# A change to a kernel

A Trainium2 kernel in raw Bass. Each change is traced through the code before it is run; then its result is given, and at the end why.

## The inputs

From the reference program:

~~~python
D_MODEL = 1024
BATCH = 1
SEQ = 256
DEPTH = 2
DEC_BATCH = 8
DEC_SEQ = 8
PAST_LEN = 1024
PAGE_SIZE = 128
N_EVEN = (DEPTH + 1) // 2
N_ODD = DEPTH // 2
D_A = D_MODEL // 2
DH_A = 64
H_A = D_A // DH_A
R_DECAY = 64
R_ICLR = 64
R_GATE = 128
A_PROJ = 3 * D_A + R_DECAY + R_ICLR + R_GATE
GN_EPS = 64e-5
D_B = D_MODEL // 2
H_B = 4
C_B = D_B // H_B
CHUNK = 128
D_C = D_MODEL // 2
H_C = 8
DH_C = D_C // H_C
CONV_W = 4
LRU_C = 8.0
D_D = D_MODEL // 2
H_D = 8
DH_D = D_D // H_D
DILATED = ((128, 1), (512, 4), (2048, 16))
WINDOW_MAX = 2048
ATT_BLOCK = 128
N_BUCKETS = 32
BUCKET_MAX_DIST = WINDOW_MAX
NEG_BIG = -1e30
N_GROUPS = 4
EXP_PER_GROUP = 4
N_EXPERTS = N_GROUPS * EXP_PER_GROUP
TOP_K_INNER = 2
D_EXPERT = 512
NORM_EPS = 1e-6
kernel_name = 'hybrid_rwkv7_gmlp_rglru_dilated_hmoe_step'
~~~

The reference program's inputs, by name, type and shape:

~~~text
x_prompt: float32 [1, 256, 1024]
x_sample: float32 [8, 8, 1024]
state_wkv: float32 [1, 8, 8, 64, 64]
state_shift: float32 [1, 8, 1792]
state_conv: float32 [1, 8, 3, 512]
state_rglru: float32 [1, 8, 512]
cache_k: float32 [1, 8, 1024, 8, 64]
cache_v: float32 [1, 8, 1024, 8, 64]
norm_mix: float32 [2, 1024]
norm_ffn: float32 [2, 1024]
norm_final: float32 [1024]
w_in_even: float32 [1, 1024, 2816]
w_out_even: float32 [1, 1024, 1024]
shift_mu: float32 [1, 1792]
decay_w0: float32 [1, 512]
decay_up: float32 [1, 64, 512]
iclr_a0: float32 [1, 512]
iclr_up: float32 [1, 64, 512]
gate_up: float32 [1, 128, 512]
key_k: float32 [1, 512]
key_a: float32 [1, 512]
bonus_r_k: float32 [1, 8, 64]
lnx_g: float32 [1, 512]
lnx_b: float32 [1, 512]
sgu_norm_g: float32 [1, 512]
sgu_norm_b: float32 [1, 512]
sgu_w: float32 [1, 4, 128, 128]
sgu_b: float32 [1, 4, 128]
w_in_odd: float32 [1, 1024, 2560]
w_out_odd: float32 [1, 1024, 1024]
conv_w: float32 [1, 4, 512]
conv_b: float32 [1, 512]
rgate_w: float32 [1, 8, 64, 64]
rgate_b: float32 [1, 512]
igate_w: float32 [1, 8, 64, 64]
igate_b: float32 [1, 512]
lru_lambda: float32 [1, 512]
rel_bias: float32 [32, 8]
router_group_w: float32 [2, 1024, 4]
router_group_b: float32 [2, 4]
router_expert_w: float32 [2, 1024, 16]
router_expert_b: float32 [2, 16]
exp_w_gate: float32 [2, 16, 1024, 512]
exp_w_up: float32 [2, 16, 1024, 512]
exp_w_down: float32 [2, 16, 512, 1024]
~~~

## The kernel

This version passes the check below. Parts that the changes do not touch are left out, as marked.

~~~python
from collections import namedtuple
from contextlib import ExitStack
import concourse.bass as bass
from concourse import mybir
F32 = mybir.dt.float32
F32R = mybir.dt.float32r
ALU = mybir.AluOpType
ACT = mybir.ActivationFunctionType
AX = mybir.AxisListType.X
P = 128
D = 1024
KT = D // P
# ... lines 13 to 16 left out
HT = 4
A_TILES = 14
NE = 16
# ... lines 20 to 28 left out
MOE_CHUNKS = NE * EXPERT_CHUNKS
# ... lines 30 to 33 left out
AT_MOE0 = AT_OUT0 + OUT_CHUNKS
AT_IN1 = AT_MOE0 + MOE_CHUNKS
AT_OUT1 = AT_IN1 + IN1_CHUNKS
AT_MOE1 = AT_OUT1 + OUT_CHUNKS
STREAM = AT_MOE1 + MOE_CHUNKS
W_RING, RAW_RING = 2, 3
MOE_W_RING, MOE_RAW_RING = 4, 6
PHASES = (AT_IN0, AT_OUT0, AT_MOE0, AT_IN1, AT_OUT1, AT_MOE1)
# ... lines 42 to 50 left out
    at, out = 0, {}
# ... lines 52 to 55 left out
def counted(*names):
    return {name: i + 1 for i, name in enumerate(names)}
# ... lines 58 to 85 left out
PCOL, NPARAM = columns(PARAMS)
CCOL, NCONST = columns(CONSTS)
def phase(c):
    return max(at for at in PHASES if at <= c)
def in_moe(c):
    return phase(c) in (AT_MOE0, AT_MOE1)
RAW_FIRST = {AT_OUT0: 2, AT_OUT1: 2}
W_FIRST = {AT_MOE0: 2, AT_MOE1: 2}
RAW_SLOT = [(c - phase(c) + RAW_FIRST.get(phase(c), 0)) % (MOE_RAW_RING if in_moe(c) else RAW_RING) for c in range(STREAM)]
W_SLOT = [(c - phase(c) + W_FIRST.get(phase(c), 0)) % (MOE_W_RING if in_moe(c) else W_RING) for c in range(STREAM)]
W_SLOT[AT_IN1] = MOE_W_RING
def last_in_slot(slots, c):
# ... lines 98 to 104 stand in the diff
    return tiles_through(c - 1) + i + 1
EXPERT_TILES = 24
def decoder_layers(nc, ins, outs, stop=None):
    with ExitStack() as ctx:
# ... lines 109 to 111 left out
        def S(name):
            if name not in made:
                made[name] = ctx.enter_context(nc.semaphore(name))
            return made[name]
# ... lines 116 to 123 left out
        small = sb("small", [P, 380])
        ARENA = 22144
        ARENA_AT = 229344 - 4 * ARENA
        def overlay(name, at, shape, dt):
            return nc.alloc_sbuf_tensor_at(name, shape, dt, offset=ARENA_AT + 4 * at)
        arena = overlay("arena", 0, [P, ARENA], F32)
        H32_AT = 16512 + 4 * KT * T
        h32_r = nc.alloc_sbuf_tensor_at("h32_r", [P, KT * T], F32R, offset=H32_AT)
        LOW = 16896
        raw = overlay("raw", -LOW, [P, RAW_RING, CHUNK_ELEMS], F32)
        w_hi = overlay("w_hi", 6144 - LOW, [P, W_RING, CHUNK_ELEMS], F32R)
        w_lo = overlay("w_lo", 10240 - LOW, [P, W_RING, CHUNK_ELEMS], F32R)
        hid_hi = overlay("hid_hi", 14336 - LOW, [P, HT, T], F32R)
        hid_lo = overlay("hid_lo", 15616 - LOW, [P, HT, T], F32R)
        gu = overlay("gu", 14336 - LOW, [P, HT, T], F32)[:, :, :]
        sbias = overlay("sbias", 15616 - LOW, [P, HT, T], F32)[:, :, :]
        hi_more = overlay("hi_more", 5760, [P, MOE_W_RING - W_RING, CHUNK_ELEMS], F32R)
        lo_more = overlay("lo_more", 9856, [P, MOE_W_RING - W_RING, CHUNK_ELEMS], F32R)
        raw_more = overlay("raw_more", 13952, [P, MOE_RAW_RING - RAW_RING, CHUNK_ELEMS], F32)
        w_first = overlay("w_first", 0, [P, 2, CHUNK_ELEMS], F32R)
        y_parts = overlay("y_parts", 20096, [P, 2, D], F32R)
        ps = ctx.enter_context(nc.psum_tensor("ps", [P, 8, 512], F32))
# ... lines 146 to 167 left out
        lt = small[:, 0:60].rearrange("p (a b) -> p a b", a=3)
        ra = small[:, 60:120].rearrange("p (a b) -> p a b", a=3)
        rb = small[:, 120:180].rearrange("p (a b) -> p a b", a=3)
        rc = small[:, 180:240].rearrange("p (a b) -> p a b", a=3)
        rs = small[:, 288:324].rearrange("p (a b) -> p a b", a=12)
        eps_norm = small[:, 324:325]
        eps_gn = small[:, 325:326]
# ... lines 175 to 188 left out
        w_space = overlay("w_space", 6144 - LOW, [P, 8192], F32)
        def heads_of(at, n=64, low=False):
            v = w_space[:, at:at + 8 * n] if low else arena[:, at:at + 8 * n]
            return v.rearrange("p (s t) -> p s t", s=8)
        def work_set(at, low=False):
# ... lines 194 to 208 left out
        w_end = small[:, 330:378].rearrange("p (a b) -> p a b", a=HT)
# ... lines 210 to 212 left out
        roots, rinv = small[:, 60:87], small[:, 87:114]
        gn_root, gn_rinv = small[:, 114:138], small[:, 138:162]
        mu_left, key_left, zero = small[:, 162:176], small[:, 176:180], small[:, 326:327]
        gates_rstd = state_flat[:, 192:243].rearrange("p (a b) -> p a b", a=3)
        gates_tok, rstd_tok = gates_rstd[:, :, 0:16], gates_rstd[:, :, 16:17]
        sums_sq = state_flat[:, 243:249].rearrange("p (h a) -> p h a", h=2)
        rms_base, rms_root = state_flat[:, 249:252], state_flat[:, 252:255]
        hot_r = overlay("hot", 5696, [P, 12], F32R)
# ... lines 221 to 223 left out
        def next_reads(eng, ins_):
            steps[0] += 1
            ins_.then_inc(S("vector_step"), 1)
            eng.wait_ge(S("vector_step"), steps[0])
# ... lines 228 to 242 left out
        def split_hi(eng, c):
            if c >= STREAM:
                return
            eng.wait_ge(S(f"raw_loaded{RAW_SLOT[c]}"), 16 * RAW_LOADS[c])
            if W_LAST[c] is not None:
                eng.wait_ge(S("tile_done"), tiles_through(W_LAST[c]))
            eng.activation(hi_slot(W_SLOT[c]), raw_chunk(c), ACT.Copy).then_inc(S("w_hi_made"), 1)
        def split_lo(eng, c):
            if c >= STREAM:
                return
            eng.wait_ge(S("w_hi_made"), c + 1)
            eng.tensor_tensor(lo_slot(W_SLOT[c]), raw_chunk(c), hi_slot(W_SLOT[c]), ALU.subtract).then_inc(S("w_lo_made"), 1)
        def tile_product(eng, bank, slot, m, x_hi, x_lo, follow=False):
            hi, lo = (v(slot).rearrange("p (m k n) -> p m k n", m=2, k=KT) for v in (hi_slot, lo_slot))
            for k in range(KT):
                if follow and k % 4 == 0:
                    eng.wait_ge(S("norm_lo"), k // 4 + 1)
                eng.matmul(ps[:, bank, 0:T], hi[:, m, k, :], x_hi[:, k, :], start=(k == 0), stop=False)
                eng.matmul(ps[:, bank, 0:T], hi[:, m, k, :], x_lo[:, k, :], start=False, stop=False)
                mm = eng.matmul(ps[:, bank, 0:T], lo[:, m, k, :], x_hi[:, k, :], start=False, stop=(k == KT - 1))
# ... lines 263 to 265 left out
        def norm_act(eng, i, split, ready=None, between=None):
            for q in range(4):
                if ready is not None:
                    eng.wait_ge(S(ready[0]), ready[1] + 2 * q + 2)
                eng.activation(squares(i)[:, 2 * q:2 * q + 2, :], xt[:, 2 * q:2 * q + 2, :], ACT.Square).then_inc(S("norm_sq"), 1)
# ... lines 271 to 275 left out
        def norm_root(eng, i):
            eng.wait_ge(S("norm_ms"), i + 1)
            eng.activation(s_root, ps[:, 2 if i == 2 else 0, 0:T], ACT.Sqrt, bias=eps_norm, scale=1.0 / D).then_inc(S("norm_root"), 1)
# ... lines 279 to 288 left out
        def norm_dve(eng, i, weight, split):
            eng.wait_ge(S("norm_root"), i + 1)
            eng.reciprocal(s_rstd, s_root).then_inc(S("norm_rstd"), 1)
# ... lines 292 to 301 left out
        def half_product(eng, bank, slot, m, x_hi, x_lo, k0, start, stop):
            hi, lo = (v(slot).rearrange("p (k n) -> p k n", k=4) for v in (hi_slot, lo_slot))
            cols = slice(P * m, P * m + P)
            for k in range(4):
                eng.matmul(ps[:, bank, 0:T], hi[:, k, cols], x_hi[:, k0 + k, :], start=(start and k == 0), stop=False)
                eng.matmul(ps[:, bank, 0:T], hi[:, k, cols], x_lo[:, k0 + k, :], start=False, stop=False)
                mm = eng.matmul(ps[:, bank, 0:T], lo[:, k, cols], x_hi[:, k0 + k, :], start=False, stop=(stop and k == 3))
            return mm
        def dense_products(eng, at):
            def chunk_ready(c, it):
                eng.wait_ge(S("w_lo_made"), c + 1 + (0 if it is None else EXPERT_CHUNKS * it))
            def gate(c, e, it=None):
                more = 0 if it is None else HT * it
                for half in range(2):
                    chunk_ready(c + half, it)
                    for m in range(HT):
                        if e and half == 0:
                            eng.wait_ge(S("silu_made"), HT * (e - 1) + m + 1 + more)
# ... lines 320 to 342 left out
        def front_pe(eng, layer, i):
            first, second = HALF_BANKS[layer]
            taken = S(f"out{layer}_taken")
            def turn_tokens(half, tile_, ks):
                a, b = TOKEN_TILES[tile_]
# ... lines 348 to 362 left out
            elif i == HT + 1:
                eng.wait_ge(taken, HT + 1)
                logits(HT)
                bias = params[0:20, PCOL[f"router_b{layer}"][0]:][:, 0:1]
                eng.matmul(ps[:, second[0], 64:84], bias.broadcast_to((20, P)), ident[0:20, 0:20], start=True, stop=True)
# ... lines 368 to 374 left out
            else:
                eng.wait_ge(taken, HT + 3)
                for n in range(3):
                    turn_tokens(1, n, (2,))
                logits(HT + 2)
                eng.wait_ge(taken, KT)
# ... lines 381 to 387 stand in the diff
                    eng.matmul(ps[:, second[2], 0:T], h_hi[:, 0, 0:P], h_hi[:, 0, :], start=True, stop=True)
            filler(3)
            eng.wait_ge(S("logits_sb"), layer + 1)
            for i, (a, b) in enumerate(TOKEN_TILES):
                mm = eng.transpose(ps[0:b - a, second[0], 20 * i:20 * i + 20], logits_ch[:, a:b], ident[0:20, 0:20])
            mm.then_inc(S("logits_tok"), 1)
            filler(20)
            eng.wait_ge(S("hot_made"), layer + 1)
            rank = ps[:, second[1], :]
            eng.matmul(rank[:, 0:8], tri_r, hot_r[:, 0:8], start=True, stop=False, skip_group_check=True)
            eng.matmul(rank[0:64, 8:12], tri_r[0:64, 0:64], hot_r[0:64, 8:12], start=False, stop=False, skip_group_check=True)
            for i, (a, b) in enumerate(TOKEN_TILES):
                n = 3 - i
                mm = eng.matmul(rank[:, 4 * i + 4:16].rearrange("p (a b) -> p a b", a=n), ones_r[0:b - a, :],
                                hot_r[0:b - a, 4 * i:4 * i + 4].unsqueeze(1).broadcast_to((b - a, n, 4)), start=False, stop=(i == 2), skip_group_check=True)
            mm.then_inc(S("placed"), 1)
# ... lines 404 to 411 stand in the diff
            norm_pe(eng, ni)
            for q in range(2):
                eng.wait_ge(S("norm_lo"), 2 * ni + q + 1)
            gate(at, e0)
            up(at + 2, e0)
            eng.wait_ge(S("gates_tok"), layer + 1)
            eng.wait_ge(S("silu_made"), HT * e0 + HT)
            for i, (a, b) in enumerate(((0, 128), (128, 256), (256, 320))):
# ... lines 420 to 428 left out
            with eng.Fori(0, NE - 1) as it:
                gate(at + 4, e0 + 1, it)
                down(at + 6, e0, it)
                up(at + 8, e0 + 1, it)
            down(at + MOE_CHUNKS - 2, e0 + NE - 1)
# ... lines 434 to 440 left out
        def moe_act(eng, layer, at):
            first, second = HALF_BANKS[layer]
            if layer:
                tensor_did(eng, "s_out3")
                eng.activation(small[:, 327:328], eps_norm, ACT.Sqrt)
# ... lines 446 to 450 left out
            def squared(n):
                a, b = TOKEN_TILES[n % 3]
                eng.wait_ge(S("x_turned"), 6 * layer + n + 1)
                eng.activation(tok_lo[n // 3][0:b - a, n % 3, :], ps[0:b - a, first[n % 3], :], ACT.Square, accum_out=sums_sq[0:b - a, n // 3, n % 3:n % 3 + 1])\
                   .then_inc(S("squared"), 1)
            def high(n):
                a, b = TOKEN_TILES[n % 3]
                eng.activation(tok_hi[0:b - a, n % 3, 512 * (n // 3):512 * (n // 3) + 512], ps[0:b - a, first[n % 3], :], ACT.Copy).then_inc(S("tok_high"), 1)
            eng.wait_ge(S("sums_set"), layer + 1)
            for n in range(3):
                squared(n)
# ... lines 462 to 470 left out
            for n in range(3, 6):
                squared(n)
            eng.wait_ge(S("rms_base"), layer + 1)
            for i, (a, b) in enumerate(TOKEN_TILES):
                eng.wait_ge(S("squared"), 6 * layer + 4 + i)
                eng.activation(rms_root[0:b - a, i:i + 1], sums_sq[0:b - a, 1, i:i + 1], ACT.Sqrt, bias=rms_base[0:b - a, i:i + 1], scale=1.0 / D)\
                   .then_inc(S("rms_root"), 1)
# ... lines 478 to 489 left out
        def dense_split_hi(eng, at, c, it=None):
# ... lines 491 to 494 left out
        def dense_split_lo(eng, at, c, it=None):
# ... lines 496 to 498 left out
        def dense_act(eng, layer, at):
            ni, e0 = 1 + 2 * layer, NE * layer
# ... lines 501 to 503 left out
            def silu(e, it=None):
                if e:
                    eng.wait_ge(S("hid_lo_made"), e + (0 if it is None else it))
                for m in range(HT):
                    eng.wait_ge(S("tile_done"), tile(at + 1 if it is None else at + 5, m) + (0 if it is None else EXPERT_TILES * it))
                    eng.activation(hid[:, m, :], ps[:, m, 0:T], ACT.Silu).then_inc(S("silu_made"), 1)
                    if m % 2:
                        dense_split_hi(eng, at, (at + (2 if e == e0 else 6)) + m // 2, it)
# ... lines 512 to 514 left out
            silu(e0)
# ... lines 516 to 522 left out
            hidden(e0)
            with eng.Fori(0, NE - 1) as it:
                silu(e0 + 1, it)
                for c in range(8, 12):
                    dense_split_hi(eng, at, at + c, it)
                hidden(e0 + 1, it)
            if layer == 0:
                eng.wait_ge(S("gated"), NE)
                split_hi(eng, AT_IN1)
            for name, n in (("route_kept", 4), ("x_hi_made", 8), ("y_hi_kept", 8)):
                eng.sem_inc(S(name), n)
        def front_dve(eng, layer, at, i):
# ... lines 535 to 540 left out
            elif i == HT + 1:
                for n in range(3):
                    token_low(eng, layer, n)
                eng.wait_ge(S("squared"), 6 * layer + 3)
                eng.tensor_scalar(rms_base, sums_sq[:, 0, :], 1.0 / D, 1e-6, ALU.mult, ALU.add).then_inc(S("rms_base"), 1)
            elif i == HT + 2:
                split_lo(eng, at + 1)
        def token_low(eng, layer, n):
            a, b = TOKEN_TILES[n % 3]
# ... lines 550 to 553 left out
        def moe_dve(eng, layer, at):
# ... lines 555 to 561 left out
            eng.wait_ge(S("rms_root"), 3 * layer + 3)
            next_reads(eng, eng.reciprocal(rstd_tok, rms_root.unsqueeze(2)))
            raw_tok, bias = ps[:, second[0], 0:60].rearrange("p (a b) -> p a b", a=3), ps[:, second[0], 64:84]
            eng.tensor_tensor(lt[:, 0:2, :], raw_tok[:, 0:2, :], rstd_tok[:, 0:2, :].broadcast_to((P, 2, 20)), ALU.mult)
            next_reads(eng, eng.tensor_tensor(lt[0:64, 2, :], raw_tok[0:64, 2, :], rstd_tok[0:64, 2, :].broadcast_to((64, 20)), ALU.mult))
            eng.tensor_tensor(lt[:, 0:2, :], lt[:, 0:2, :], bias.unsqueeze(1).broadcast_to((P, 2, 20)), ALU.add)
            next_reads(eng, eng.tensor_tensor(lt[0:64, 2, :], lt[0:64, 2, :], bias[0:64], ALU.add))
# ... lines 569 to 583 left out
            for i, (a, b) in enumerate(TOKEN_TILES):
# ... lines 585 to 619 left out
        def expert_gates(eng, layer):
# ... lines 621 to 628 left out
            next_reads(eng, eng.reciprocal(r[9], r[9]))
# ... lines 630 to 633 left out
        def dense_dve(eng, layer, at):
            ni, e0 = 1 + 2 * layer, NE * layer
# ... lines 636 to 639 left out
            def gated(e, it=None):
                at_e = T * (e - e0) + (0 if it is None else T * it)
                g = gate_all[:, bass.ds(at_e, T)] if it is not None else gate_all[:, at_e:at_e + T]
                eng.wait_ge(S("silu_made"), HT * (e + 1) + (0 if it is None else HT * it))
# ... lines 644 to 652 left out
            def add_down(e, it=None, c=None):
                done = "down_added" if it is not None else "final_added"
                for m in range(2 * HT):
                    more = 0 if it is None else 2 * HT * it
                    eng.wait_ge(S("tile_done"), tile(at + MOE_CHUNKS - 2 if it is None else at + 6, m) + (0 if it is None else EXPERT_TILES * it))
                    if e > e0 or it is not None:
# ... lines 659 to 667 left out
            gated(e0)
            hidden(e0)
            with eng.Fori(0, NE - 1) as it:
                dense_split_lo(eng, at, at + 6, it)
                dense_split_lo(eng, at, at + 7, it)
                gated(e0 + 1, it)
                add_down(e0, it, at + 8)
                dense_split_lo(eng, at, at + 10, it)
                dense_split_lo(eng, at, at + 11, it)
                hidden(e0 + 1, it)
            add_down(e0 + NE - 1)
            if layer == 0:
                split_lo(eng, AT_IN1)
# ... lines 681 to 686 left out
        TOKEN_TILES = ((0, 128), (128, 256), (256, 320))
        flag = small[:, 378:379].bitcast(mybir.dt.int32)
        tok_hi = overlay("tok_hi", 0, [P, 3, D], F32R)
        tok_lo = [overlay("tok_lo0", 14336 - LOW, [P, 3, 512], F32R), overlay("tok_lo1", 20096, [P, 3, 512], F32R)]
        select_r = overlay("select_r", 3072, [P, 3, 4 * P], F32R)
        select = select_r[:, :, :].bitcast(F32).rearrange("p i (g s) -> p i g s", g=4)
        places = take(4608, P)
        sum_ops = overlay("sum_ops", 4736, [P, 2 * P], F32R)
# ... lines 695 to 701 left out
        x_more.append(overlay("x_last", 4736, [P, 512], F32R)[:, :])
        x_hi, x_lo = ([v[:, :, :].rearrange("p a b -> p (a b)")[:, 512 * k:512 * k + 512] for k in range(5)] + x_more[3 * n:3 * n + 3]
                      for n, v in enumerate((h_hi, h_lo)))
        h_tok_hid = hid[:, :, :].rearrange("p a b -> p (a b)")[:, 0:512]
        ht_hi, ht_lo = (v[:, :, :].rearrange("p a b -> p (a b)")[:, 0:512].rearrange("p (k n) -> p k n", k=HT) for v in (hid_hi, hid_lo))
        GATE_BANK, UP_BANK, TURN_BANK, DOWN_BANK, MOVE_BANK = 0, 1, 2, 3, 5
        ROUTE_BANK = (1, 5, 6, 7)
        SCATTERED = ((), (0, 1, 2), (3, 4, 5), (6, 7))
        FINAL_BANK = ((5, 6), (7, 0), (1, 2))
        final_w, y_rows = overlay("final_w", 0, [P, D], F32)[:, :], overlay("y_rows", D, [P, 3, D], F32)[:, :, :]
        def turn_rows(eng, i, n, stop=False):
            a, b = TOKEN_TILES[i]
            for k in range(HT):
                mm = eng.matmul(ps[0:b - a, FINAL_BANK[i][n], P * k:P * k + P], xt[:, HT * n + k, a:b], ident, start=(k == 0),
# ... lines 716 to 719 left out
        def sorted_pe(eng, layer, at):
            e0 = NE * layer
            def product(c, q, bank, between=None):
                slots = slice(P * q, P * q + P)
                for n in range(2):
                    eng.wait_ge(S("x_lo_made"), KT * layer + 4 * n + 4)
                    eng.wait_ge(S("w_lo_made"), c + n + 1)
                    hi, lo = (v(W_SLOT[c + n]).rearrange("p (k n) -> p k n", k=4) for v in (hi_slot, lo_slot))
                    out = ps[:, bank, :]
                    for k in range(4):
                        xh, xl = x_hi[4 * n + k][:, slots], x_lo[4 * n + k][:, slots]
# ... lines 731 to 736 left out
            def turn(e):
                eng.wait_ge(S("hid_made"), e0 + e + 1)
                if e0 + e:
                    eng.wait_ge(S("hid_lo_made"), e0 + e)
# ... lines 741 to 743 left out
            def down(c, e, between=None):
                eng.wait_ge(S("hid_lo_made"), e0 + e + 1)
                for n in range(2):
# ... lines 747 to 749 left out
                    hi, lo = (v(W_SLOT[c + n]).rearrange("p (k n) -> p k n", k=4) for v in (hi_slot, lo_slot))
# ... lines 751 to 758 left out
            def gather():
                def part(k, i):
                    a, b = TOKEN_TILES[i]
                    cols = slice(P * k, P * k + P)
                    eng.matmul(ps[:, k, :], tok_hi[0:b - a, i, cols], select_r[0:b - a, i, :], start=(i == 0), stop=False)
# ... lines 764 to 774 left out
            def scatter(q, ks):
                for k in ks:
# ... lines 777 to 779 left out
                    elif k >= 3:
                        eng.wait_ge(S("down_added"), 2 * HT * e0 + 32 * q + 4 * (k - 2))
# ... lines 782 to 784 left out
            def place_rows(g):
                bank = ROUTE_BANK[g]
                eng.wait_ge(S("x_lo_made"), KT * layer + bank + 1)
                eng.wait_ge(S("gates_tok"), layer + 1)
                for i, (a, b) in enumerate(TOKEN_TILES):
                    eng.transpose(ps[:, bank, a:b], select[0:b - a, i, g, :], ident[0:b - a, 0:b - a])
# ... lines 791 to 796 stand in the diff
                q, i = e // 4, e % 4
                c = expert_chunk(at, e)
                if e0 + e:
                    eng.wait_ge(S("silu_made"), HT * (e0 + e))
                product(c, q, GATE_BANK, (lambda: turn(e - 1)) if e else None)
                if e:
                    down(c + 2, e - 1)
                if e0 + e:
                    eng.wait_ge(S("hid_made"), e0 + e)
                if e == 0:
                    eng.wait_ge(S("route_kept"), 4 * layer + 1)
                product(c + (4 if e else 2), q, UP_BANK, (lambda: place_rows(e + 1)) if e < 3 else None)
# ... lines 809 to 815 stand in the diff
            else:
                eng.wait_ge(S("down_added"), 2 * HT * e0 + 96)
                for i, n in ((0, 0), (0, 1), (1, 0)):
                    turn_rows(eng, i, n)
# ... lines 820 to 823 left out
                for n in range(2):
                    eng.wait_ge(S("y_kept"), 2 * (4 * layer + 3) + n + 1)
                    cols = slice(512 * n, 512 * n + 512)
                    for i, (a, b) in enumerate(TOKEN_TILES):
                        out = ps[0:b - a, FINAL_BANK[i][n], :]
                        eng.matmul(out, slot_rows[3][:, a:b], y_hi[:, cols], start=False, stop=False, skip_group_check=True)
                        eng.matmul(out, slot_rows[3][:, a:b], y_lo[:, cols], start=False, stop=True, skip_group_check=True).then_inc(S("rows_done"), 1)
            for name, n in (("norm_ms", 1), ("gates_back", 1), ("gate_bc", NE)):
                eng.sem_inc(S(name), n)
        def sorted_act(eng, layer, at):
            e0 = NE * layer
            def hid_split(e):
                eng.wait_ge(S("hid_turned"), e0 + e + 1)
# ... lines 837 to 843 left out
            def gathered_hi(k):
                eng.wait_ge(S("gathered"), KT * layer + k + 1)
                eng.activation(x_hi[k], ps[:, k, :], ACT.Identity, bias=zero, scale=par(f"norm_ffn{layer}", k)).then_inc(S("x_hi_made"), 1)
# ... lines 847 to 859 left out
            for e in range(NE):
# ... lines 861 to 871 left out
                eng.activation(h_tok_hid, ps[:, GATE_BANK, :], ACT.Silu, scale=slot_gates[:, q, NE:NE + 1]).then_inc(S("silu_made"), HT)
# ... lines 873 to 879 left out
                for n in todo[4:]:
                    split_hi(eng, n)
                if e < 3:
                    route_kept(e + 1)
# ... lines 884 to 889 stand in the diff
                eng.sem_inc(S(name), n)
        def sorted_dve(eng, layer, at):
            e0 = NE * layer
            def hid_split(e):
                eng.wait_ge(S("hid_hi_made"), e0 + e + 1)
# ... lines 895 to 903 left out
            def y_keep_lo(q, half):
                eng.wait_ge(S("y_hi_kept"), 2 * (4 * layer + q) + half + 1)
                cols = slice(512 * half, 512 * half + 512)
                eng.tensor_tensor(y_lo[:, cols], ps[:, DOWN_BANK + half, :], y_hi[:, cols], ALU.subtract).then_inc(S("y_kept"), 1)
            def gathered_lo(k):
                eng.wait_ge(S("x_hi_made"), KT * layer + k + 1)
                eng.scalar_tensor_tensor(x_lo[k], ps[:, k, :], par(f"norm_ffn{layer}", k), x_hi[k], ALU.mult, ALU.subtract).then_inc(S("x_lo_made"), 1)
# ... lines 911 to 915 left out
            eng.tensor_tensor(gates_tok, gates_tok, rstd_tok.broadcast_to((P, 3, 16)), ALU.mult).then_inc(S("gates_tok"), 1)
# ... lines 917 to 920 left out
            for e in range(NE):
# ... lines 922 to 938 left out
                if e == NE - 1 and layer == 0:
                    split_lo(eng, AT_IN1)
                if i == 0:
                    eng.wait_ge(S("route_kept"), 4 * layer + q + 1)
                eng.wait_ge(S("silu_made"), HT * (e0 + e + 1))
# ... lines 944 to 950 left out
            if layer == 0:
                add(3, range(KT))
            else:
                eng.sem_inc(S("final_added"), KT)
# ... lines 955 to 983 stand in the diff
                if i % 2 == 0:
                    eng.wait_ge(S("w_lo_made"), c + 1)
                if i >= 8:
                    eng.wait_ge(S(f"{n}_taken"), i - 7)
                mm = tile_product(eng, i % 8, W_SLOT[c], i % 2, h_hi, h_lo)
                mm.then_inc(S("tile_done"), 1)
        def out_proj_act(eng, at, done=0):
            for c in range(done, OUT_CHUNKS):
                split_hi(eng, at + c)
        def out_proj_dve(eng, n, at, done=0):
            for c in range(done, 2):
                split_lo(eng, at + c)
            for i in range(KT):
# ... lines 997 to 1000 left out
                front_dve(eng, 1, AT_MOE1, i)
# ... lines 1002 to 1009 left out
        def mix0_act(eng):
            eng.wait_ge(S("constants_set"), 2)
            for q in range(4):
                eng.wait_ge(S(f"x_loaded{q // 2}"), 16)
                eng.activation(squares(0)[:, 2 * q:2 * q + 2, :], xt[:, 2 * q:2 * q + 2, :], ACT.Square).then_inc(S("norm_sq"), 1)
# ... lines 1015 to 1026 left out
            def sgu_squares():
                eng.wait_ge(S("mix0_vector"), MIX0_VECTOR["sgu_centred"])
                eng.activation(sq_gv, gv, ACT.Square).then_inc(S("sgu_sq"), 1)
            def decay():
                for j in range(HT):
                    eng.wait_ge(S("lora_done"), j + 1)
                    eng.activation(s1[:, j, :], ps[:, 4 + j, 0:T], ACT.Sigmoid, bias=par("decay_w0", j)).then_inc(S("decay_sig"), 1)
            def iclr():
                for j in range(HT):
                    eng.wait_ge(S("lora_done"), HT + j + 1)
                    eng.activation(s4[:, j, :], ps[:, 4 + j, 0:T], ACT.Sigmoid, bias=par("iclr_a0", j)).then_inc(S("iclr_made"), 1)
            def key_squares():
                for j in range(HT):
                    eng.wait_ge(S("shift_mixed"), K_MIXED - HT + j + 1)
                    eng.activation(s6[:, j, :], K_T[:, j, :], ACT.Square, scale=par("key_k", j)).then_inc(S("kk_sq"), 1)
            def key_factor():
                eng.wait_ge(S("iclr_made"), HT)
                for j in range(HT):
                    eng.activation(s5[:, j, :], s4[:, j, :], ACT.Identity, bias=key_left[:, j:j + 1], scale=par("key_a", j)).then_inc(S("key_factor"), 1)
            def roots_made():
                eng.wait_ge(S("mix0_vector"), MIX0_VECTOR["roots_in"])
                eng.activation(roots, roots, ACT.Sqrt).then_inc(S("roots_made"), 1)
            def decays(i):
                eng.wait_ge(S("mix0_vector"), MIX0_VECTOR["log_prev"])
                to, src, scale = ((s3, s2, -0.6065306597126334), (s1, s1, -0.6065306597126334), (s2, s2, 0.6065306597126334))[i]
                eng.activation(to, src, ACT.Exp, scale=scale).then_inc(S("decays_made"), 1)
            def vn_shifted():
                eng.wait_ge(S("mix0_vector"), MIX0_VECTOR["vn_scaled"])
                for j in range(HT):
                    eng.activation(gv[:, j, :], gv[:, j, :], ACT.Identity, bias=par("sgu_b", j)).then_inc(S("vn_made"), 1)
# ... lines 1057 to 1066 left out
            for n, i in enumerate(IN0_ORDER):
                eng.wait_ge(S("tile_done"), tile(AT_IN0, n))
                out = ps[:, IN0_BANK[n], 0:T]
                if i < A_TILES:
                    eng.activation(shift_out[:, i, :], ps[:, IN0_BANK[n], TP - 1:T:NS], ACT.Copy)
                    eng.activation(xs[:, i, :], out, ACT.Identity, bias=zero, scale=mu_left[:, i:i + 1]).then_inc(S("in0_taken"), 1)
# ... lines 1073 to 1105 left out
            eng.activation(gn_root, ps[:, 0, 0:24], ACT.Sqrt, bias=eps_gn, scale=1.0 / 64).then_inc(S("gn_root"), 1)
            for n, name in enumerate(("ya_first", "ya_made")):
                eng.wait_ge(S("mix0_vector"), MIX0_VECTOR[name])
                eng.activation(h_hi[:, 2 * n:2 * n + 2, :], s1[:, 2 * n:2 * n + 2, :], ACT.Copy).then_inc(S("ya_hi"), 1)
        def mix0_dve(eng):
            eng.memset(small[:, 0:60], 0.0).then_inc(S("constants_set"), 1)
            eng.memset(zero, 0.0)
            eng.memset(eps_norm, 1e-6)
# ... lines 1114 to 1148 left out
            def roots_turned():
                eng.wait_ge(S("roots_made"), 1)
                eng.reciprocal(rinv, roots).then_inc(S("mix0_vector"), 1)
# ... lines 1152 to 1188 left out
            for n, i in enumerate(IN0_ORDER):
# ... lines 1190 to 1229 left out
            eng.reciprocal(gn_rinv, gn_root).then_inc(S("mix0_vector"), 1)
# ... lines 1231 to 1267 left out
        def mix0_pe(eng):
            def warm(n):
                for _ in range(n):
                    eng.matmul(ps[:, 4, 0:T], hid_hi[:, 0, 0:P], hid_hi[:, 0, :], start=True, stop=True)
# ... lines 1272 to 1333 left out
            for n, i in enumerate(IN0_ORDER):
# ... lines 1335 to 1341 left out
                tile_product(eng, IN0_BANK[n], W_SLOT[c], n % 2, h_hi, h_lo, n == 0).then_inc(S("tile_done"), 1)
# ... lines 1343 to 1649 left out
        def wkv_act(eng):
# ... lines 1651 to 1707 left out
            for b in range(NB):
                eng.activation(qv[0:TS, :, b, :].rearrange("p (j w) v -> p w j v", w=2), SET_S.e2[0:TS].rearrange("p (w j) v -> p w j v", w=2),
                               ACT.Identity, bias=zero[0:TS], scale=const("own_batch", TS)[:, b:b + 1]).then_inc(S("qe_made"), 1)
# ... lines 1711 to 1897 left out
        def load_kv(eng, n):
# ... lines 1899 to 1901 left out
            eng.dma_start(kv_slots[n % KV_RING], ins[f"{what}_{('far', 'near')[half]}"][b]).then_inc(S(f"kv_loaded{n % KV_RING}"), 16)
# ... lines 1903 to 1910 left out
        def mix1_act(eng):
            eng.activation(small[:, 327:328], eps_norm, ACT.Sqrt)
            for k in range(KT):
                eng.wait_ge(S("final_added"), k + 1)
                eng.activation(h_hi[:, k, :], xt[:, k, :], ACT.Identity, bias=zero, scale=par("norm_mix1", k)).then_inc(S("raw_hi"), 1)
            for q in range(4):
                eng.activation(squares(2)[:, 2 * q:2 * q + 2, :], xt[:, 2 * q:2 * q + 2, :], ACT.Square).then_inc(S("norm_sq"), 1)
# ... lines 1918 to 1922 left out
            eng.activation(lam[:, 1, :], lam[:, 1, :], ACT.Exp, scale=-1.0).then_inc(S("mix1_scalar"), 1)
# ... lines 1924 to 1928 left out
            def gate_out(j):
                tensor_did(eng, f"gate{j}")
                src = ps[:, UNIT_BANK[UNIT["gate", j]], 0:T]
                if j < HT:
                    eng.activation(lru_a[:, j, :], src, ACT.Sigmoid, bias=par("rgate_b", j)).then_inc(S("gate_taken"), 1)
                else:
                    eng.activation(lru_i[j - HT], src, ACT.Sigmoid, bias=par("igate_b", j - HT)).then_inc(S("gate_taken"), 1)
# ... lines 1936 to 1992 left out
            eng.activation(lru_m, lru_a, ACT.Tanh, scale=-1.0).then_inc(S("mix1_scalar"), 1)
# ... lines 1994 to 1999 left out
            eng.activation(lru_m, lru_m, ACT.Sqrt).then_inc(S("mix1_scalar"), 1)
# ... lines 2001 to 2014 left out
        def mix1_dve(eng):
# ... lines 2016 to 2027 left out
            eng.reciprocal(s_rstd, s_root).then_inc(S("norm_rstd"), 1)
            eng.wait_ge(S("norm_rstd"), 3)
            def tile_out(t):
                eng.wait_ge(S("tile_done"), tile(AT_IN1, max(t, 1)))
# ... lines 2032 to 2113 left out
            def prompt_norm(h):
                r = h % 2
                scalar_did(eng, f"p_exp{h}")
                next_reads(eng, eng.reciprocal(stat_p[:, r, 2, :], stat_p[:, r, 1, :]))
# ... lines 2118 to 2175 left out
            split_lo(eng, AT_IN1 + 5)
# ... lines 2177 to 2183 left out
            for t in range(8, V_DONE):
                tile_out(t)
                if t % 2:
                    split_lo(eng, AT_IN1 + t // 2 + 2)
# ... lines 2188 to 2196 left out
            split_lo(eng, AT_IN1 + 8)
# ... lines 2198 to 2209 left out
            split_lo(eng, AT_IN1 + 9)
# ... lines 2211 to 2249 left out
            for n, cols in enumerate((slice(0, TP), slice(TP, T))):
# ... lines 2251 to 2253 left out
                eng.tensor_tensor(h_lo[:, 4:8, cols], q1[:, :, cols], h_hi[:, 4:8, cols], ALU.subtract).then_inc(S("y_lo"), 1)
        def mix1_pe(eng):
            def warm(n):
                for _ in range(n):
                    eng.matmul(ps[:, 0, 0:T], w_first[:, 0, 0:P], w_first[:, 0, 0:T], start=True, stop=True)
# ... lines 2259 to 2262 left out
            def first_tiles():
                hi, lo = (v(W_SLOT[AT_IN1]).rearrange("p (m k n) -> p m k n", m=2, k=KT) for v in (hi_slot, lo_slot))
# ... lines 2265 to 2272 left out
            def in1_tile(t):
                c = AT_IN1 + t // 2
                eng.wait_ge(S("w_lo_made"), c + 1)
                bank = bank_free(UNIT["tile", t])
                tile_product(eng, bank, W_SLOT[c], t % 2, h_hi, h_lo).then_inc(S("tile_done"), 1)
# ... lines 2278 to 2282 left out
            def v1_turn():
                eng.wait_ge(S("in1_taken"), V_DONE)
                for i, (a, b) in enumerate(((0, 128), (128, 256), (256, 320))):
# ... lines 2286 to 2362 left out
            def sample_out(p):
                vector_did(eng, f"s_masked{p}")
                for j in range(HT):
                    mm = eng.matmul(ps[:, FAR_BANK, 16 * j:16 * j + 16], o_masked[:, P * (j % 2):P * (j % 2) + P],
                                    const("same_query")[:, 16 * (j // 2):16 * (j // 2) + 16], start=True, stop=True)
# ... lines 2368 to 2374 stand in the diff
                in1_tile(t)
            in1_tile(12)
            v1_turn()
            prompt_scores(0)
# ... lines 2379 to 2436 left out
        def out1_rows(eng, i, ks, start, stop):
            c = AT_OUT1 + i // 2
            eng.wait_ge(S("w_lo_made"), c + 1)
            hi, lo = (v(W_SLOT[c]).rearrange("p (m k n) -> p m k n", m=2, k=KT) for v in (hi_slot, lo_slot))
# ... lines 2441 to 2453 left out
        def _(eng):
# ... lines 2455 to 2467 left out
            for c in range(RAW_RING, AT_MOE0 + RAW_RING):
# ... lines 2469 to 2471 left out
            for c in range(AT_MOE0 + RAW_RING, AT_IN1 + RAW_RING):
                load_chunk(eng, c)
            eng.wait_ge(S("tile_done"), tiles_through(AT_IN1 - 1))
            eng.wait_ge(S("w_lo_made"), AT_IN1)
# ... lines 2476 to 2483 left out
            for c in range(AT_IN1 + RAW_RING, AT_OUT1):
# ... lines 2485 to 2494 left out
            for c in range(AT_OUT1 + RAW_RING, AT_MOE1 + RAW_RING):
                load_chunk(eng, c)
            eng.wait_ge(S("out1_taken"), 1)
            for c in range(AT_MOE1 + RAW_RING, STREAM):
                load_chunk(eng, c)
            for name, n in (("gathered", 2 * KT), ("route_kept", 8), ("gated", 2 * NE)):
# ... lines 2501 to 2507 stand in the diff
        def _(eng):
            mix0_act(eng)
            out_proj_act(eng, AT_OUT0, 2)
            moe_act(eng, 0, AT_MOE0)
            mix1_act(eng)
            out_proj_act(eng, AT_OUT1, 2)
            moe_act(eng, 1, AT_MOE1)
            final_act(eng)
        @block.vector
        def _(eng):
            mix0_dve(eng)
            moe_dve(eng, 0, AT_MOE0)
            mix1_dve(eng)
            out_proj_dve(eng, "out1", AT_OUT1, 2)
            moe_dve(eng, 1, AT_MOE1)
            final_dve(eng)
# ... lines 2524 to 2532 stand in the diff
            eng.wait_ge(S("norm_loaded"), 32)
            eng.wait_ge(S("small_loaded"), 16 * 7)
            rows, at = router[:, :, :, :].rearrange("p l k n -> p (l k) n"), PCOL["norm_ffn0"][0]
            eng.tensor_tensor(rows, rows, params[:, at:at + 2 * KT].unsqueeze(2).broadcast_to((P, 2 * KT, 20)), ALU.mult).then_inc(S("router_scaled"), 1)
# ... lines 2537 to 2560 left out
        at, n = CCOL[name]
# ... lines 2562 to 2598 left out
def lay_out(inputs):
# ... lines 2600 to 2604 left out
    x = np.concatenate([g["x_prompt"].reshape(TP, D), g["x_sample"].reshape(TS, D)], 0)
    a["x"] = x.T.reshape(KT, P, T).transpose(1, 0, 2)
    stream = np.empty((STREAM, P, CHUNK_ELEMS), np.float32)
# ... lines 2608 to 2611 left out
    place(AT_IN0, g["w_in_even"][0].reshape(D, 2 * IN0_CHUNKS, P)[:, list(IN0_ORDER)].reshape(D, -1), 2)
    place(AT_OUT0, g["w_out_even"][0], 2)
    place(AT_IN1, g["w_in_odd"][0].reshape(D, 2 * IN1_CHUNKS, P)[:, list(IN1_ORDER)].reshape(D, -1), 2)
    place(AT_OUT1, g["w_out_odd"][0], 2)
    for layer, at in enumerate((AT_MOE0, AT_MOE1)):
# ... lines 2617 to 2628 left out
        at, n = PCOL[name]
# ... lines 2630 to 2643 left out
    a["final_w"] = g["norm_final"].reshape(1, D)
# ... lines 2645 to 2654 left out
    for n, key in enumerate(("rgate_w", "igate_w")):
# ... lines 2656 to 2679 left out
OUTS = {"y": (P, 3, D), "shift": (P, A_TILES, 9), "wkv_p": (P, HT, 64), "wkv_s": (P, HT, NB, 64), "chunk_v": (P, HT, TS),
        "conv": (P, HT, 27), "lru": (P, HT, 9), "key": (P, HT, T), "value": (P, HT, T)}
def gather(o):
    rows = lambda v: v.transpose(2, 1, 0).reshape(v.shape[2], -1)
    y = o["y"].transpose(1, 0, 2).reshape(3 * P, D)[:T]
# ... lines 2685 to 2689 left out
    return (y[None, :TP], y[TP:].reshape(NB, NS, D), wkv_p, shift[None, :1], conv[None, None, :3], lru[None, :1],
# ... lines 2691 to 2704 left out
~~~

## The check

Each version is built for the chip and then run in the instruction-level simulator with its race detector on. The run must end, and the outputs must be finite and agree with the reference within bounds. A version can fail by a data race, a semaphore race, a deadlock, NaN or inf, wrong values, a read of memory that it has not written, or a refusal by the build. The simulator fills memory that was never written with NaN and refuses most reads of bytes that still belong to an earlier tile.

## Change 1, to the kernel above

~~~diff
--- before.py
+++ after.py
@@ -98,7 +98,7 @@
     return max((i for i in range(c) if slots[i] == slots[c]), default=None)
 RAW_LAST = [last_in_slot(RAW_SLOT, c) for c in range(STREAM)]
 RAW_LOADS = [sum(RAW_SLOT[i] == RAW_SLOT[c] for i in range(c + 1)) for c in range(STREAM)]
-W_LAST = [AT_IN1 - 3 if c == AT_IN1 else last_in_slot(W_SLOT, c) for c in range(STREAM)]
+W_LAST = [AT_IN1 - 7 if c == AT_IN1 else last_in_slot(W_SLOT, c) for c in range(STREAM)]
 def tiles_through(c):
     return sum(4 if in_moe(i) else 2 for i in range(c + 1))
 def tile(c, i):
@@ -381,7 +381,7 @@
                 logits(HT + 3)
                 for n in range(3):
                     turn_tokens(1, n, (3,))
-        def moe_pe(eng, layer, at):
+        def moe_pe(eng, layer, at, rest=lambda: None):
             first, second = HALF_BANKS[layer]
             def filler(n):
                 for _ in range(n):
@@ -404,8 +404,10 @@
             filler(6)
             with eng.If(read_flag(eng, layer)):
                 sorted_pe(eng, layer, at)
+                rest()
             with eng.Else():
                 dense_pe(eng, layer, at)
+                rest()
         def dense_pe(eng, layer, at):
             ni, e0 = 1 + 2 * layer, NE * layer
             gate, up, down = dense_products(eng, at)
@@ -791,6 +793,10 @@
                 for i, (a, b) in enumerate(TOKEN_TILES):
                     mm = eng.matmul(ps[:, bank, T:PG], select[0:b - a, i, g, :], gates_rstd[0:b - a, i, :], start=(i == 0), stop=(i == 2))
                 mm.then_inc(S("turned_route"), 1)
+            def keep_busy(n):
+                eng.wait_ge(S("silu_made"), HT * (e0 + NE))
+                for _ in range(n):
+                    eng.matmul(ps[:, GATE_BANK, :], x_hi[0][:, 0:P], x_hi[0], start=True, stop=True)
             gather()
             place_rows(0)
             for e in range(NE):
@@ -809,7 +815,9 @@
                 if q and i < 3:
                     scatter(q - 1, SCATTERED[i + 1])
             if layer == 0:
+                keep_busy(4)
                 turn(NE - 1)
+                keep_busy(6)
                 down(at + MOE_CHUNKS - 2, NE - 1)
                 eng.wait_ge(S("down_added"), 2 * HT * e0 + 96)
                 scatter(3, range(KT))
@@ -884,6 +892,8 @@
             if layer == 0:
                 split_hi(eng, AT_IN1)
             hid_split(NE - 1)
+            if layer:
+                eng.activation(small[:, 327:328], eps_norm, ACT.Sqrt)
             y_keep(3, 0)
             y_keep(3, 1)
             for name, n in (("norm_sq", 4), ("norm_root", 1), ("norm_hi", 2), ("gates_ch", 1), ("gate_rows", NE)):
@@ -955,29 +965,43 @@
             eng.sem_inc(S("down_added"), 32)
             for name, n in (("norm_rstd", 1), ("norm_h", KT), ("norm_lo", 2)):
                 eng.sem_inc(S(name), n)
+        sq_left = [overlay(f"sq_left{n}", 6144 - LOW + 512 * n, [P, 512], F32)[:, :] for n in range(6)]
+        def final_rows(n):
+            a, b = TOKEN_TILES[n % 3]
+            return b - a, ps[0:b - a, FINAL_BANK[n % 3][n // 3], :], y_rows[0:b - a, n % 3, 512 * (n // 3):512 * (n // 3) + 512]
         def final_act(eng):
-            eng.activation(small[:, 327:328], eps_norm, ACT.Sqrt)
+            def root(i):
+                m = final_rows(i)[0]
+                eng.wait_ge(S("rms_base"), 3)
+                eng.wait_ge(S("squared"), 16 + i)
+                eng.activation(rms_root[0:m, i:i + 1], sums_sq[0:m, 1, i:i + 1], ACT.Sqrt, bias=rms_base[0:m, i:i + 1], scale=1.0 / D)\
+                   .then_inc(S("rms_root"), 1)
             for n in range(6):
-                a, b = TOKEN_TILES[n % 3]
+                m, row, _ = final_rows(n)
                 eng.wait_ge(S("rows_done"), n + 1)
-                eng.activation(y_rows[0:b - a, n % 3, 512 * (n // 3):512 * (n // 3) + 512], ps[0:b - a, FINAL_BANK[n % 3][n // 3], :], ACT.Square,
-                               accum_out=sums_sq[0:b - a, n // 3, n % 3:n % 3 + 1]).then_inc(S("squared"), 1)
-            eng.wait_ge(S("rms_base"), 3)
-            for i, (a, b) in enumerate(TOKEN_TILES):
-                eng.wait_ge(S("squared"), 16 + i)
-                eng.activation(rms_root[0:b - a, i:i + 1], sums_sq[0:b - a, 1, i:i + 1], ACT.Sqrt, bias=rms_base[0:b - a, i:i + 1], scale=1.0 / D)\
-                   .then_inc(S("rms_root"), 1)
+                eng.activation(sq_left[n][0:m, :], row, ACT.Square, accum_out=sums_sq[0:m, n // 3, n % 3:n % 3 + 1]).then_inc(S("squared"), 1)
+            for i in range(3):
+                root(i)
+            for i in range(3):
+                m, _, out = final_rows(3 + i)
+                eng.wait_ge(S("final_weighted"), 4 + i)
+                eng.wait_ge(S("final_rstd"), i + 1)
+                eng.activation(out, out, ACT.Identity, bias=zero[0:m, :], scale=rstd_tok[0:m, i, :]).then_inc(S("y_second"), 1)
         def final_dve(eng):
-            eng.wait_ge(S("squared"), 15)
-            eng.tensor_scalar(rms_base, sums_sq[:, 0, :], 1.0 / D, 1e-6, ALU.mult, ALU.add).then_inc(S("rms_base"), 1)
             eng.wait_ge(S("final_w_loaded"), 16)
-            for i, (a, b) in enumerate(TOKEN_TILES):
+            for n in range(6):
+                m, row, out = final_rows(n)
+                eng.wait_ge(S("squared"), 13 + n)
+                eng.tensor_tensor(out, row, final_w[0:m, 512 * (n // 3):512 * (n // 3) + 512], ALU.mult).then_inc(S("final_weighted"), 1)
+                if n == 2:
+                    eng.tensor_scalar(rms_base, sums_sq[:, 0, :], 1.0 / D, 1e-6, ALU.mult, ALU.add).then_inc(S("rms_base"), 1)
+            for i in range(3):
+                m, _, out = final_rows(i)
                 eng.wait_ge(S("rms_root"), 7 + i)
-                next_reads(eng, eng.reciprocal(rstd_tok[0:b - a, i, :], rms_root[0:b - a, i:i + 1]))
-                for n in range(2):
-                    cols = slice(512 * n, 512 * n + 512)
-                    eng.scalar_tensor_tensor(y_rows[0:b - a, i, cols], ps[0:b - a, FINAL_BANK[i][n], :], rstd_tok[0:b - a, i, :], final_w[0:b - a, cols],
-                                             ALU.mult, ALU.mult).then_inc(S("y_scaled"), 1)
+                eng.reciprocal(rstd_tok[0:m, i, :], rms_root[0:m, i:i + 1]).then_inc(S("final_rstd"), 1)
+                eng.wait_ge(S("final_rstd"), i + 1)
+                eng.wait_ge(S("final_weighted"), i + 1)
+                eng.tensor_scalar(out, out, rstd_tok[0:m, i, :], None, ALU.mult).then_inc(S("y_scaled"), 1)
         def project_pe(eng, n, at, chunks):
             for i in range(2 * chunks):
                 c = at + i // 2
@@ -2368,7 +2392,7 @@
                 mm.then_inc(S("mix1_tensor"), 1)
             eng.wait_ge(S("w_lo_made"), AT_IN1 + 1)
             eng.wait_ge(S("final_added"), 4)
-            warm(30)
+            warm(12)
             first_tiles()
             norm_pe(eng, 2)
             for t in range(2, V_DONE):
@@ -2501,7 +2525,8 @@
                 eng.wait_ge(S(name), n)
             eng.dma_start(final_w, ins["final_w"].broadcast_to((P, D))).then_inc(S("final_w_loaded"), 16)
             for i, (a, b) in enumerate(TOKEN_TILES):
-                eng.wait_ge(S("y_scaled"), 2 * i + 2)
+                eng.wait_ge(S("y_scaled"), i + 1)
+                eng.wait_ge(S("y_second"), i + 1)
                 eng.dma_start(outs["y"][0:b - a, i, :], y_rows[0:b - a, i, :]).then_inc(S("y_stored"), 16)
             eng.wait_ge(S("y_stored"), 48)
         @block.scalar
@@ -2524,9 +2549,10 @@
         @block.tensor
         def _(eng):
             mix0_pe(eng)
-            moe_pe(eng, 0, AT_MOE0)
-            mix1_pe(eng)
-            moe_pe(eng, 1, AT_MOE1)
+            def second_layer():
+                mix1_pe(eng)
+                moe_pe(eng, 1, AT_MOE1)
+            moe_pe(eng, 0, AT_MOE0, second_layer)
         @block.gpsimd
         def _(eng):
             eng.memset(hid_hi[:, 0, :].bitcast(F32), 1.0).then_inc(S("warm_set"), 1)
~~~

### Trace

1. Hunks in order.
- `W_LAST[AT_IN1]`: `AT_IN1 - 3` becomes `AT_IN1 - 7`, the `tile_done` wait before writing `w_first`.
- `moe_pe` gains `rest`, called in both `If` and `Else`.
- `keep_busy(4)` and `keep_busy(6)`: matmuls from `x_hi[0]` into bank 0, layer 0.
- `sorted_act`: dummy `Sqrt` into `small[:, 327:328]` for layer 1.
- `final_act`/`final_dve`: new `sq_left`, `final_weighted`, `final_rstd`, `y_second`; `y_scaled` now one per tile.
- `warm(30)` becomes `warm(12)`.
- Sync waits: `y_scaled` and `y_second` at i+1.
- Tensor block: layer 1 work becomes `second_layer`, traced into each branch.

2. Earlier `w_first`. An expert has 24/4 = 6 chunks, so layer 0 has 96. Relative chunks 88, 89 are the gate of expert 15, 90, 91 the down of 14, 92, 93 the up of 15, and 94, 95 the last down. The wait moves from 93 to 89. `w_first` covers arena 0..4096 (2 x 2048), over `tok_hi` (0..3072) and part of `select_r` (3072..4608). Which PE work between 89 and 93 reads those bytes? `gather()` reads `tok_hi` and `select_r` before the loop. `place_rows(e + 1)` runs only for e < 3. Both precede the gate of expert 15, and matmuls complete in program order by the Trainium skill's TensorE page.

3. Could `x_more` lie there, being read by the up product? Its last member is `x_last` at 4736. The other five are on left-out lines; `h32_r` has 2560 elements, exactly five blocks of 512, but this is only consistent, not proof. They can hardly lie in `tok_hi`, since `gathered_hi(k)` writes x while later gathers read it. `slot_rows[3]` is read by `scatter(3, ...)` after 93 even in the passing version, so the old wait did not protect it. `scatter(2, (6, 7))` at e = 14 precedes chunk 88. Nothing printed breaks.

4. Is there a cycle? ACT reaches `split_hi(AT_IN1)` after `silu` of expert 15; DVE reaches `split_lo(AT_IN1)` before consuming that silu. The split needs only gate 15, already required by the silu. A lower threshold cannot add a cycle. In the dense path `eng.wait_ge(S("gated"), NE)` still stands in front of the split.

5. `keep_busy`. Bank 0 was last read by the silu of expert 15; `eng.wait_ge(S("silu_made"), HT * (e0 + NE))` = 64 at layer 0 orders the overwrite. Operands are F32R SBUF slices, [P, 128] and [P, 512]; the output is 512 fp32, one bank, with start and stop set. Does something rewrite `h_hi` during the read? The next printed write is `mix1_act`, after `final_added`, which follows `scatter(3, range(KT))` later on PE. Closed. ACT does not wait on PE to make silu 15 beyond the gate product, so the wait is satisfiable.

6. The dummy Sqrt writes `small[:, 327:328]`, a column that printed code uses only for such table-loading activations. It reads the constant `eps_norm`. The dense path lacks it, but the real roots still run.

7. Branch restructuring. Sorted: `sorted_pe`, then `mix1_pe`, then `moe_pe(1)` with its own nested branch. Dense: `dense_pe`, then the same. At runtime PE executes one copy, in the former order. The closing `sem_inc` lines of `sorted_pe` precede `rest()`, so counts at layer 1 are unchanged. `S(name)` reuses entries of `made`. The second copy is traced after the first; mutable Python state would matter. The printed mutable counter, `steps[0]`, belongs to `next_reads`, used on DVE. `bank_free` and `read_flag` are left out and cannot be judged. Nested control flow on one engine remains a small builder risk.

8. `sq_left`: six blocks of 512 from 6144 to 9216 in the low area, inside `w_hi` (6144..10240). Layer 1 chunks 94, 95 have slots (94+2)%4 = 0 and 1, so the last down reads exactly those bytes. ACT waits `rows_done` >= n + 1. In the sorted path that matmul follows a `y_kept` wait for quarter 3, whose data come from that down. DVE reads of `w_hi` are ordered through `w_lo_made` to PE. Closed; the dense increments are on left-out lines, but final rows need all downs.

9. Final pipeline by hand. `squared` is 12 after two layers. n = 0: ACT squares bank 5, giving 13; DVE waits 13 and then reads bank 5 into `y_rows`. Thus ACT and DVE reads of one bank are ordered. n = 3: bank 6, count 16; n = 5: bank 2, count 18. PE writes banks 5, 7, 1 and then 6, 0, 2; none is rewritten after its `rows_done`. The multiply has one PSUM input and one SBUF input, which is legal.

10. Is `rms_base` complete? DVE makes it at n == 2 after `squared` >= 15, so all three first-half sums exist. ACT writes other columns, `sums_sq[:, 1, :]`. `root(0)` waits for `rms_base` 3 and `squared` 16; its completion makes `rms_root` 7. DVE reaches that wait after all six multiplies, while ACT has issued all six squares first. No cycle.

11. Same-engine hazards. The reciprocal increments `final_rstd`, and DVE waits i + 1 before using the column as a scalar. `final_weighted` >= i + 1 covers the half written at n = i. ACT waits `final_weighted` >= 4 + i for n = 3 + i, and `final_rstd` >= i + 1. Last trip: 6 and 3, m = 64. Numerically, x*w*rstd replaces x*rstd*w. `zero[0:m, :]` and `rstd_tok[0:m, i, :]` are both [m, 1]; `zero` is set early and still used as a bias in layer 1.

12. `y_rows` (1024..4096) is now first written by DVE, not ACT. Each write follows `squared` 13 + n, no earlier than the old ACT write after `rows_done` n + 1. `final_w` (0..1024) is awaited. Output DMA i waits both halves; each semaphore reaches 3, so it ends.

13. `warm(12)` only reduces filler; its `w_lo_made` wait stands.

14. No fault is found. The riskiest access is the earlier write of `w_first`; gate 15 lying after every `gather` and `place_rows` closes it on the printed lines. The remaining doubt is the twice-traced `second_layer` and its unseen helpers. The forecast is a pass.

Verdict before the run: it passes the check (chance of passing: 82 in 100).

### Result

The version passed the check. It also gave the right result on a Trainium2 chip.

## Why change 1 passed

A near version failed with a semaphore race:

~~~text
SemaphoreRace: SP (I-608) waits for semaphore $127 y_scaled >= 2, which can be met by Activation (I-2302) (incremented it to 1), DVE (I-4540) (incremented it to 2) and also by DVE (I-4540) (incremented it to 2), DVE (I-4545) (incremented it to 4): on hardware the wait may pass after either.
~~~

From that version to this one:

~~~diff
--- before.py
+++ after.py
@@ -987,5 +987,5 @@
                 eng.wait_ge(S("final_weighted"), 4 + i)
                 eng.wait_ge(S("final_rstd"), i + 1)
-                eng.activation(out, out, ACT.Identity, bias=zero[0:m, :], scale=rstd_tok[0:m, i, :]).then_inc(S("y_scaled"), 1)
+                eng.activation(out, out, ACT.Identity, bias=zero[0:m, :], scale=rstd_tok[0:m, i, :]).then_inc(S("y_second"), 1)
         def final_dve(eng):
             eng.wait_ge(S("final_w_loaded"), 16)
@@ -2526,5 +2526,6 @@
             eng.dma_start(final_w, ins["final_w"].broadcast_to((P, D))).then_inc(S("final_w_loaded"), 16)
             for i, (a, b) in enumerate(TOKEN_TILES):
-                eng.wait_ge(S("y_scaled"), 2 * i + 2)
+                eng.wait_ge(S("y_scaled"), i + 1)
+                eng.wait_ge(S("y_second"), i + 1)
                 eng.dma_start(outs["y"][0:b - a, i, :], y_rows[0:b - a, i, :]).then_inc(S("y_stored"), 16)
             eng.wait_ge(S("y_stored"), 48)
~~~

The final stage now has two producers for the output tiles. DVE scales the first half of each tile and ACT the second half. ACT waits for DVE's reciprocal of the tile, but nothing orders ACT's scaling of a tile against DVE's scaling of that tile or the next. The store of tile i needs both halves. The near version let both engines increment `y_scaled` and kept `eng.wait_ge(S("y_scaled"), 2 * i + 2)`. For i = 0 the threshold is 2. The message shows it can be met by one Activation increment plus one DVE increment, or by two DVE increments, the second belonging to the next tile. In that second case `dma_start` could read tile 0 while ACT's half is unscaled.

This version gives each engine its own counter: DVE increments `y_scaled`, ACT increments `y_second`, and SP waits `i + 1` on both. Each counter has one producer working in tile order, so count i + 1 means that producer's half of tile i is finished. The rule comes from the message: a threshold that different sets of the engines' increments can meet, with nothing ordering those increments against each other or after the wait, does not identify which work is done.

The values on DVE and ACT are guarded by `final_weighted` and `final_rstd`, both incremented by DVE only.

The trace in hindsight. The forecast was right. Step 12 holds the deciding line, "Output DMA i waits both halves", but it gives only the total of 3 and not that each semaphore has a single producer; step 14 instead ranks the early `w_first` write as riskiest. The counts of steps 2 and 9 hold: 16 experts of 6 chunks give 96, gate 15 sits at relative chunks 88 and 89, and `squared` runs from 12 to 18. Steps 3, 7 and 8 rest partly on left-out lines (`x_more`, `bank_free`, `read_flag`, the dense increments). The run settles that the build accepts the twice-traced `second_layer` with its nested branches, and the chip gave the right result. Whether a run took the dense branch is not shown.

To carry over. When a change splits one producer's work between two engines, with equal increments and neither part ordered after the other, check that each consumer's wait counts each engine on its own semaphore, unless the increments it does not count are ordered after the wait or after those it counts; without such an order a summed threshold can be met by one engine running ahead.
